# A change to a kernel

A Trainium2 kernel in raw Bass. Each change is traced through the code before it is run; then its result is given, and at the end why.

## The inputs

From the reference program:

~~~python
D_MODEL = 1024
BATCH = 1
SEQ = 256
DEPTH = 2
HEAD_DIM = 64
MEM_LEN = 256
MEM_HEADS = 4
MEM_WIDTH = MEM_HEADS * HEAD_DIM
MIX_WIDTH = D_MODEL
CONV_CH = MIX_WIDTH - MEM_WIDTH
CONV_WIDTH = 31
SWA_Q_HEADS = 12
SWA_KV_HEADS = 4
SWA_GROUP = SWA_Q_HEADS // SWA_KV_HEADS
SWA_Q_WIDTH = SWA_Q_HEADS * HEAD_DIM
SWA_KV_WIDTH = SWA_KV_HEADS * HEAD_DIM
WINDOW = 128
BLOCK = 128
D_FF_DENSE = 2816
N_EXPERTS = 8
TOP_K = 2
D_FF_EXPERT = 3584
N_EVEN = (DEPTH + 1) // 2
N_ODD = DEPTH // 2
RMS_EPS = 1e-6
LN_EPS = 1e-5
ALIBI_MAX_BIAS = 8.0
NEG_INF = -1e30
ROT_DIM = HEAD_DIM // 4
ROPE_THETA = 500000.0
DIL_GROUPS = ((128, 1), (512, 4), (2048, 16))
HEADS_PER_DIL_GROUP = 2
N_HEADS_A = len(DIL_GROUPS) * HEADS_PER_DIL_GROUP
N_HEADS_B = 6
N_HEADS_M = 4
MOBA_BLOCK = 256
MOBA_TOPK = 3
MOBA_Q_CHUNK = 32
N_MEM = 256
D_FF = 4 * D_MODEL
N_BRANCH = 3
WIDTH_A = N_HEADS_A * HEAD_DIM
WIDTH_A_OUT = HEADS_PER_DIL_GROUP * HEAD_DIM
WIDTH_B = N_HEADS_B * HEAD_DIM
def setup_inputs(seed=0):
    out = dict(first_inputs(seed))
    for name, value in second_inputs(seed + 1).items():
        if name != "x":
            out[name + "_2"] = value
    return out
def setup_inputs(seed=0):
    import zlib
    import numpy as np
    out = dict(_drawn_inputs(seed))
    spreads = {}
    factors = {'mem_norm_g': 4.192,
     'mem_k_norm_g': 8.0,
     'cv_memq_norm_g': 8.0,
     'sw_q_norm_g': 3.449,
     'sw_k_norm_g': 3.804,
     'sw_memq_norm_g': 8.0,
     'norm_mix_2': 3.961,
     'norm_mem_2': 8.0}
    for name, (base, spread) in spreads.items():
        noise = np.random.default_rng([zlib.crc32(name.encode()), seed]).standard_normal(out[name].shape)
        drawn = base * np.exp(spread * noise) if base else spread * noise
        out[name] = jnp.asarray(drawn.astype(out[name].dtype))
    for name, factor in factors.items():
        out[name] = (out[name] * factor).astype(out[name].dtype)
    return out
~~~

## The kernel

This version passes the check below. Parts that the changes do not touch are left out, as marked.

~~~python
import numpy as np
import concourse.bass as bass
from concourse import mybir
from contextlib import ExitStack
F32, F32R, I32 = mybir.dt.float32, mybir.dt.float32r, mybir.dt.int32
ACT, ALU, AX = mybir.ActivationFunctionType, mybir.AluOpType, mybir.AxisListType
P = 128
T = 2
S = T * P
D = 1024
KD = D // P
HD = 64
EPS, LN_EPS = 1e-6, 1e-5
# ... lines 14 to 20 stand in the diff
KE = FFE // P
FF2 = 4096
TURN = 8
MAXJOB = 2 * TURN + 1
SLOTS = 4
GATHER_AT = 5
DEEP = 7
LOOK = 3
QKV2 = 2560
TILES_SMX = 6
# ... lines 31 to 37 stand in the diff
PER_TURN = {k: TURN * v for k, v in PER_JOB.items()}
PER_LAYER = dict(p=PANELS_B, g=30, t=16, n=2, h=0, s=16, a=6, r=16, v=8, o=6, u=6, k=10, va=0)
SMALL = dict(mem_g=8, cvn=8, cvf=8, swn=8, swf=8, bglu=12, dww=FC * TAPS, dwb=FC, lng=FC, lnb=FC,
             memk=1, cvq=1, swmq=1, swq=1, swk=1, sinks=12, router=KD * NE, norms2=48)
CONST = dict(ident=P, tri=P, ones=P, iota=P, slope=12, low=64,
             dist=2 * S, win=2 * S, dil4=2 * S, dil16=2 * S, causal=2 * S, cosx=T * 16, sinx=T * 16)
def columns(table):
    at, out = 0, {}
# ... lines 46 to 50 left out
CO, NCO = columns(CONST)
MASKS = CO["dist"][0]
# ... lines 53 to 58 left out
    for i, (at, n) in enumerate(plan):
# ... lines 60 to 64 left out
SLOTS_MEM = [(6, 1), (8, 1)]
SLOTS_SWA = [(0, 1), (2, 1), (4, 1), (6, 1), (8, 1), (0, 1), (2, 1), (4, 1)]
SLOTS_HYB = [(6, 1), (8, 1), (0, 3), (6, 1), (8, 1), (0, 1)]
# ... lines 68 to 75 left out
def build(nc, d):
    ctx = ExitStack()
    with ctx:
        cursor = [16512]
        def sb(name, shape, dt, at=None):
            size = int(np.prod(shape[1:])) * 4
            if at is None:
                at = cursor[0]
                cursor[0] += (size + 31) // 32 * 32
            return nc.alloc_sbuf_tensor_at(name, shape, dt, offset=at)
        raw = sb("raw", [P, SLOTS, 1024], F32)
        qkT = sb("qkT", [P, 14, S], F32)
# ... lines 88 to 92 left out
        xhi = sb("xhi", [P, KD, S], F32R)
        xlo = sb("xlo", [P, KD, S], F32R)
        region = cursor[0]
# ... lines 96 to 104 left out
        z = sb("z", [P, T, QKV2], F32, region)
        gates = sb("gates", [P, T, 3 * D], F32, region + 20480)
        chi = sb("chi", [P, KD, S], F32R, region + 45056)
# ... lines 108 to 114 stand in the diff
        mkv = sb("mkv", [P, T, 512], F32)
        mkT = sb("mkT", [P, 2, S], F32)
        SMX = sb("SMX", [P, TILES_SMX, T, S], F32)
        scratch = SMX[:, :, :, :].rearrange("p a c d -> p (a c d)")
        pt_at = cursor[0]
        sb("PT", [P, 2, 2 * S], F32)
        sg = sb("sg", [P, 2, 512], F32)
        PT = sb("PT2", [P, 2, 2, 2 * S], F32, pt_at)
        bias = sb("bias", [P, 12, T, S], F32, region + 20480)
        junk = sb("junk", [P, T, D], F32, pt_at)
        att = sb("att", [P, 2, S], F32, region + 63488)
        zeros = sb("zeros", [P, 1], F32)
        nsink = sb("nsink", [P, 12], F32)
        smx_at = pt_at - TILES_SMX * T * S * 4
# ... lines 129 to 135 stand in the diff
        def norm_cols(w, back=0):
            c = 2 * ((w.n["n"] - back) % 4)
            return stat[:, c:c + T]
# ... lines 139 to 156 left out
        def sp(name, a=0, n=None):
            c, m = SM[name]
            return small[:, c + a:c + a + (m if n is None else n)]
        def co(name, a=0, n=None):
            c, m = CO[name]
            return const[:, c + a:c + a + (m if n is None else n)]
        ident = co("ident")
        mask = {k: co(k) for k in ("dist", "win", "dil4", "dil16", "causal")}
        L = [ctx.enter_context(nc.psum_tensor(f"L{i}", [P, 512], F32)) for i in range(4)]
        SC = [ctx.enter_context(nc.psum_tensor(f"SC{i}", [P, 512], F32)) for i in range(2)]
        TB = [ctx.enter_context(nc.psum_tensor(f"TB{i}", [P, 512], F32)) for i in range(2)]
        def sem(name):
            return ctx.enter_context(nc.semaphore(name))
# ... lines 170 to 176 left out
                self.free = sem(q + "free")
                self.tdone = sem(q + "tdone")
                self.thi = sem(q + "thi")
                self.tfree = sem(q + "tfree")
                self.nss = sem(q + "nss")
                self.nms = sem(q + "nms")
                self.nr = sem(q + "nr")
                self.nhn = sem(q + "nhn")
# ... lines 185 to 187 left out
                self.zrdy = sem(q + "zrdy")
                self.sdone = sem(q + "sdone")
                self.sfree = sem(q + "sfree")
# ... lines 191 to 204 left out
        A, B = Signals("a_"), Signals("b_")
        s_deep = [sem(f"s_deep{i}") for i in range(DEEP)]
        s_gf = sem("s_gf")
        s_in = [sem(f"s_in{i}") for i in range(4)]
        s_masks = sem("s_masks")
        s_mem2 = sem("s_mem2")
        s_out = sem("s_out")
        s_pre = sem("s_pre")
        s_ev = sem("s_ev")
        s_sig = sem("s_sig")
        s_diag = sem("s_diag")
# ... lines 216 to 221 stand in the diff
        s_fhi = sem("s_fhi")
        s_frdy = sem("s_frdy")
# ... lines 224 to 244 left out
        s_res = sem("s_res")
# ... lines 246 to 252 left out
        class Walk:
# ... lines 254 to 260 left out
            def at(self, kind, plus=0):
                v = self.n[kind] + plus
                return v if self.it is None else self.it * self.per[kind] + v
# ... lines 264 to 277 left out
            def mark(self, ins):
                self.n[self.key] += 1
                ins.then_inc(self.chain, 1)
                return self.at(self.key)
            def need(self, value):
                self.e.wait_ge(self.chain, value)
            def link(self, ins):
                self.need(self.mark(ins))
        def output_bank(w):
            return L[2 * ((w.n["g"] + 1) % 2) + w.n["o"] % 2]
# ... lines 288 to 293 stand in the diff
            cols = ((0, 512), (512, 1024), (1280, 1536))[c]
            n = T * (cols[1] - cols[0])
            return cols, scratch[:, 1024 * c:1024 * c + n].rearrange("p (t n) -> p t n", t=T)
        block = ctx.enter_context(nc.Block())
        @block.sync
        def _(e):
            def panels(s, source, n, first=0, it=None, per=0):
                for i in range(n):
                    p = first + i
# ... lines 303 to 313 stand in the diff
            with e.Fori(0, turns) as k:
                for i in range(SLOTS):
                    p = first + i
                    e.wait_ge(A.lo, k * SLOTS + (p + 1))
                    e.dma_start(raw[:, p % SLOTS, :], d["w1"][bass.ds(k * SLOTS + p, 1)].rearrange("a p n -> p (a n)")
                                ).then_inc(A.raw[p % SLOTS], 16)
# ... lines 320 to 355 left out
        def _(e):
            e.memset(halfneg[:, :], -0.5).then_inc(s_lnp, 1)
            e.wait_ge(s_lnp, 1)
            def power(ready, v, src, n, done):
                e.wait_ge(ready, v)
                e.tensor_tensor(src, src, halfneg[:, 0:1].to_broadcast([P, n]), ALU.pow).then_inc(done, 1)
# ... lines 362 to 364 left out
            def heads(w, nh, at=32):
                power(w.s.hms, w.at("h", 1), stat[:, at:at + T * nh], T * nh, w.s.hr)
# ... lines 367 to 376 stand in the diff
                                          ALU.mult)
                ins.then_inc(s_bias, 1)
# ... lines 379 to 381 left out
            e.wait_ge(s_masks, 16)
# ... lines 383 to 398 left out
        def _(e):
# ... lines 400 to 411 left out
            def chunk(w, np_, last):
                w.n["p"] += np_
                split_to(w, min(w.n["p"] + LOOK, last))
                w.n["g"] += 1
            def complete(w):
                e.wait_ge(w.s.used, w.at("p", SLOTS))
            def norm(w, src, ready, gain):
                squares(w, src, ready)
                turned(w, gain)
            def squares(w, src, ready):
                e.wait_ge(*ready)
                for t in range(T):
                    i = act(junk[:, t, :], src[:, t, :], ACT.Square, accum_out=norm_cols(w)[:, t:t + 1])
                i.then_inc(w.s.nss, 1)
                w.n["n"] += 1
            def turned(w, gain, out=None):
                e.wait_ge(w.s.used, w.at("p", SLOTS))
                for q in range(4):
                    turned_group(w, q, gain, out)
# ... lines 431 to 447 left out
            def head_squares(w, parts):
                e.wait_ge(*parts[0])
                for src, dst in parts[1]:
                    i = act(dst, src, ACT.Square)
                i.then_inc(w.s.hsq, 1)
                w.n["h"] += 1
            def turned_heads(w, groups):
                for dst, n, scale in groups:
                    e.wait_ge(w.s.tdone, w.at("t", 1))
                    bank = TB[w.n["t"] % 2][:, 0:n * S].rearrange("p (a s) -> p a s", s=S)
                    act(dst[:, :, 0:P], bank[:, :, 0:P], ACT.Copy, scale=scale).then_inc(w.s.thi, 1)
                    w.n["t"] += 1
# ... lines 460 to 466 left out
            def attention(w, pairs, slots):
# ... lines 468 to 510 left out
                w.n["a"] += len(pairs)
# ... lines 512 to 526 stand in the diff
                    split_to(w, w.n["p"] + LOOK - 3 + step)
                    for i in range(step * TAPS_PE // 4, (step + 1) * TAPS_PE // 4):
                        for k in (2 * c, 2 * c + 1):
# ... lines 530 to 575 stand in the diff
            for c in range(FF1 // 256):
                chunk(w, 4, last)
# ... lines 578 to 581 left out
                act(sg[:, c % 2, :], L[2 * (g % 2)][:, :], ACT.Silu).then_inc(s_silu, 1)
# ... lines 583 to 722 left out
        def _(e):
# ... lines 724 to 733 left out
            def chunk(w, np_, last):
                w.n["p"] += np_
                split_to(w, min(w.n["p"] + LOOK, last))
                e.wait_ge(w.s.used, w.at("p", SLOTS))
                e.wait_ge(w.s.free, w.at("g", 2))
                w.n["g"] += 1
                return L[2 * ((w.n["g"] - 1) % 2)], L[2 * ((w.n["g"] - 1) % 2) + 1]
            def mean_square(w):
                e.wait_ge(w.s.nss, w.at("n", 1))
                v.tensor_scalar(norm_cols(w), norm_cols(w), 1.0 / D, EPS, ALU.mult, ALU.add).then_inc(w.s.nms, 1)
                w.n["n"] += 1
            def scaled_rows(w, dst, src):
                mean_square(w)
                e.wait_ge(w.s.nr, w.n["n"])
                for t in range(T):
                    i = v.tensor_scalar(dst[:, t, :], src[:, t, :], norm_cols(w, 1)[:, t:t + 1], None, ALU.mult)
                i.then_inc(w.s.nhn, 1)
            def norm_rows(w, src, gain):
                scaled_rows(w, hn, src)
                turned(w, gain)
            def turned(w, gain, out=None):
                for q in range(4):
                    turned_group(w, q, gain, out)
# ... lines 757 to 775 left out
            def head_norm(w, sq, rows, c, n):
                head_sums(w, sq, c, n)
                head_scale(w, rows, c, n, w.n["h"] - 1)
# ... lines 779 to 787 left out
            def head_scale(w, rows, c, n, norm_index):
                e.wait_ge(w.s.hr, norm_index + 1)
                for t in range(T):
                    x = rows[:, t, :].rearrange("p (a k) -> p a k", k=HD)
                    r = stat[:, c + t * n:c + (t + 1) * n].unsqueeze(2).to_broadcast([P, n, HD])
                    i = v.tensor_tensor(x, x, r, ALU.mult)
                i.then_inc(w.s.zrdy, 1)
            def turned_heads(w, groups):
                for dst, n, scale in groups:
                    e.wait_ge(w.s.thi, w.at("t", 1))
                    bank = TB[w.n["t"] % 2][:, 0:n * S].rearrange("p (a s) -> p a s", s=S)
                    v.tensor_scalar(dst[:, :, P:S], bank[:, :, P:S], scale, None, ALU.mult).then_inc(w.s.tfree, 1)
                    w.n["t"] += 1
            def head_rows(w, groups):
                for i, (dst, n, scale) in enumerate(groups):
                    if i % 2 == 1:
                        e.wait_ge(w.s.hturn, w.at("k", i + 1))
# ... lines 805 to 811 stand in the diff
                    masks, causal, starts, _, _ = pairs[i]
# ... lines 813 to 815 left out
                    if user is not None:
                        e.wait_ge(w.s.rdone, w.at("r", r0 - w.n["r"] + plan[user][2] + 2 * len(pairs[user][0])))
                    for j in range(n):
                        for x in range(2):
                            e.wait_ge(w.s.sdone, w.at("s", x + 1))
                            tile = score_tile(at + x if n == 1 else at + 3 * x + j)
# ... lines 822 to 828 stand in the diff
                        w.n["s"] += 2
                    if n > 1:
                        e.wait_ge(w.s.sfree, w.at("s", 4))
# ... lines 832 to 862 left out
                steps = steps_of([len(x[0]) for x in pairs])
# ... lines 864 to 869 stand in the diff
                            scores(i + 2)
# ... lines 871 to 876 left out
            def plain(x, t, c):
# ... lines 878 to 893 left out
            v.memset(u[:, :, 0:PAD], 0.0).then_inc(s_pre, 1)
            v.memset(zeros[:, :], 0.0)
            e.wait_ge(s_in[0], 16)
            e.wait_ge(s_in[1], 16)
            v.tensor_scalar(nsink[:, :], sp("sinks"), -1.0, None, ALU.mult)
            for name in ("cvq", "swq", "swmq"):
                v.tensor_scalar(sp(name), sp(name), HD ** -0.5, None, ALU.mult).then_inc(s_pre, 1)
            v.tensor_copy(rhi[:, :], sp("router")).then_inc(s_pre, 1)
# ... lines 902 to 947 stand in the diff
                                               sp("bglu", 2 * c + f, 1), sg[:, 0, f * S:(f + 1) * S], ALU.add, ALU.mult)
# ... lines 949 to 983 stand in the diff
            for c in range(FF1 // 256):
                banks = chunk(w, 4, last)
# ... lines 986 to 988 left out
                e.sem_inc(A.free)
                e.sem_inc(s_act)
# ... lines 991 to 1041 left out
            R = scratch
# ... lines 1043 to 1296 left out
            for t in range(T):
# ... lines 1298 to 1308 left out
                v.tensor_scalar(mean, mean, 1.0 / D, EPS, ALU.mult, ALU.add).then_inc(s_var, 1)
                e.wait_ge(s_r, t + 1)
                v.scalar_tensor_tensor(hn[:, t, :], h[:, t, :], mean, mbuf[:, 0, :], ALU.mult, ALU.mult
                                       ).then_inc(B.nhn, 1)
# ... lines 1313 to 1319 stand in the diff
                    if before is not None:
                        before(step)
# ... lines 1322 to 1328 stand in the diff
                                i = mm(L[2 * (g % 2) + t][:, 0:width], x[:, k, row], y[:, slot, cols],
                                       start=(k == k0 and q == 0), stop=(k == k0 + n - 1 and q == 2))
# ... lines 1331 to 1334 left out
            def chunk_rows(w, lhi, llo, n, done):
                e.wait_ge(w.s.free, w.at("g", 1))
                g, first = w.n["g"], n - SLOTS
# ... lines 1338 to 1380 left out
            def turn(w, tiles):
                e.wait_ge(w.s.tfree, w.at("t", 1))
                for c, src in tiles:
                    i = tr(TB[w.n["t"] % 2][:, c:c + P], src, ident)
                i.then_inc(w.s.tdone, 1)
                w.n["t"] += 1
# ... lines 1387 to 1398 left out
            def early(w, src, ready):
                def before(panel):
                    if panel in (2, 3):
                        e.wait_ge(*ready)
                        turn_group(w, src, panel - 2)
                return before
            def late(w, src, ready):
                def before(panel):
                    if panel == 0:
                        e.wait_ge(w.s.tfree, w.at("t", 2))
                    if panel == 1:
                        e.wait_ge(*ready)
                        for q in range(2, 4):
                            turn_group(w, src, q)
# ... lines 1413 to 1421 stand in the diff
                    if i >= 4:
                        m = i // 2 - 1
                        e.wait_ge(w.s.hdve if i % 2 else w.s.hact, w.n["k"] // 2 + m)
                    for c, src in tiles:
# ... lines 1426 to 1442 stand in the diff
                        w.n["s"] += 2
                def transposes(i, j):
                    n, at, causal = len(pairs[i][0]), plan[i][0], pairs[i][1]
                    e.wait_ge(w.s.rcopy, w.at("r", 2))
                    for x in range(2):
                        tile = score_tile(at + x if n == 1 else at + 3 * x + j)
                        for kt in range(2):
                            for t in range(kt if causal else 0, T):
                                ins = tr(TB[x][:, kt * S + t * P:kt * S + (t + 1) * P], tile[:, t, kt * P:(kt + 1) * P],
# ... lines 1452 to 1469 left out
                def out_turn():
                    e.wait_ge(w.s.scaled, w.at("u", 1))
                    bank = L[2 * ((w.n["g"] + 1) % 2) + w.n["u"] % 2]
                    for t in range(T):
                        ins = tr(bank[:, S + t * P:S + (t + 1) * P], att[:, w.n["u"] % 2, t * P:(t + 1) * P], ident)
                    ins.then_inc(w.s.oturn, 1)
                    w.n["u"] += 1
                scores(0)
# ... lines 1478 to 1483 stand in the diff
                            if i + 2 < len(pairs):
# ... lines 1485 to 1492 left out
                return lambda i: e.wait_ge(w.s.ofree, w.at("o", i + 3 - len(pairs)))
            def mem_pairs(q0):
                return [([(q0 + i, mkT[:, i, :],
                           lambda x, kt, i=i: mkv[:, kt, 256 + (2 * i + x) * HD:256 + (2 * i + x + 1) * HD])], False)
                        for i in range(2)]
            e.drain().then_inc(A.used, SLOTS)
            e.drain().then_inc(A.rcopy, 2)
# ... lines 1500 to 1543 stand in the diff
            for c in range(3):
                chunk_tokens(w, xhi, xlo, FULL, before=rows if c == 0 else None)
            e.wait_ge(A.zrdy, 5)
            turn_heads(w, [[(c * S + t * P, z[:, t, base + c * P:base + (c + 1) * P]) for c in range(2) for t in range(T)]
                           for base in (0, 256, 512, 768, 1280)])
            e.wait_ge(A.hact, 3)
            e.wait_ge(A.hdve, 2)
# ... lines 1551 to 1632 left out
            e.wait_ge(s_res, 4)
# ... lines 1634 to 1636 left out
            w = Walk(e, B)
# ... lines 1638 to 1644 stand in the diff
                        e.wait_ge(w.s.tfree, w.at("t", 1))
                    ahead(panel)
                chunk_tokens(w, chi, clo, FULL, before=entry)
                rows = late(w, h, (s_res, l * 4 + 4))
                for c in range(11):
                    chunk_tokens(w, xhi, xlo, FULL, before=rows if c == 0 else None)
                e.wait_ge(B.zrdy, l + 1)
# ... lines 1652 to 1683 left out
def chunks_of(w, width=512):
    k, n = w.shape
    kp, nc_ = -(-k // 256), -(-n // 512)
    out = np.zeros((nc_, kp, P, 2, 512), w.dtype)
    for c in range(nc_):
        cols = w[:, c * 512:(c + 1) * 512]
# ... lines 1690 to 1695 stand in the diff
    return both.reshape(n // 256 * (k // 256), P, 1024)
def tiles(v):
    return v.reshape(-1, P).T
def constants():
# ... lines 1700 to 1702 left out
    rows = lambda m: m.reshape(T, P, S).transpose(1, 0, 2).reshape(P, T * S)
# ... lines 1704 to 1712 left out
        ident=np.eye(P), tri=(i[:, None] < i[None, :]), ones=np.ones((P, P)), iota=wide(i),
# ... lines 1714 to 1720 left out
def kernel(**a):
# ... lines 1722 to 1724 left out
    two = lambda g: np.concatenate([g, g]).reshape(P, 1)
    cv, sw = a["cv_w_in"][0], a["sw_w_in"][0]
# ... lines 1727 to 1733 stand in the diff
    wm = np.concatenate([x for e in range(NE) for x in (
        paired(a["sw_we_gate"][0, e], a["sw_we_up"][0, e]), chunks_of(a["sw_we_down"][0, e]))])
# ... lines 1736 to 1744 left out
        mem_g=tiles(a["mem_norm_g"]), cvn=tiles(a["cv_attn_norm_g"][0]), cvf=tiles(a["cv_ffn_norm_g"][0]),
        swn=tiles(a["sw_attn_norm_g"][0]), swf=tiles(a["sw_ffn_norm_g"][0]), bglu=tiles(a["cv_b_glu"][0]),
        dww=a["cv_dw_w"][0].reshape(TAPS, FC, P).transpose(2, 1, 0).reshape(P, FC * TAPS),
        dwb=tiles(a["cv_dw_b"][0]), lng=tiles(a["cv_ln_g"][0]), lnb=tiles(a["cv_ln_b"][0]),
        memk=two(a["mem_k_norm_g"]), cvq=two(a["cv_memq_norm_g"][0]), swmq=two(a["sw_memq_norm_g"][0]),
# ... lines 1750 to 1763 left out
~~~

## The check

Each version is built for the chip and then run in the instruction-level simulator with its race detector on. The run must end, and the outputs must be finite and agree with the reference within bounds. A version can fail by a data race, a semaphore race, a deadlock, NaN or inf, wrong values, a read of memory that it has not written, or a refusal by the build. The simulator fills memory that was never written with NaN and refuses most reads of bytes that still belong to an earlier tile. The race detector takes semaphore waits and drains, with what follows from them, as order. Queue order serves between TensorE's matmuls and transposes, except in the row-tile case below; on another engine it does not order a compute instruction's write after an earlier compute instruction's read, whatever the distance. It also counts as data races, when nothing orders them, two engines on one PSUM bank and 32-partition quadrant, reads included; two matmuls from different row tiles of one tiling mode into one bank and quadrant; and two Pool instructions in which different Q7 cores both read or both write the same 16 partitions, the cores being counted from each operand's start partition. A wait on an engine's compute instruction covers its earlier compute instructions. Most reads of SBUF or PSUM bytes last written under another tensor's name are refused, padding included.

## Change 1, to the kernel above

~~~diff
--- before.py
+++ after.py
@@ -14,7 +14,7 @@
 CONV, TAPS = 768, 31
 FC = CONV // P
 PAD = TAPS - 1
-TAPS_PE = 12
+TAPS_PE = 14
 TAPS_V = TAPS - TAPS_PE
 FF1 = 2816
 NE, FFE = 8, 3584
@@ -31,7 +31,7 @@
 TILES = TILES_SMX + 4
 BIG = 3.0e38
 FULL = [2, 2, 2, 2]
-PANELS_A = 4 + 3 * 4 + 4 + 8 + (FF1 // 256) * 4 + 2 * (FF1 // 256) + 12 + 8
+PANELS_A = 3 * 4 + 2 + 4 + 8 + (FF1 // 256) * 4 + 2 * (FF1 // 256) + 12 + 8
 PANELS_M = (FFE // 256) * 4 + 2 * (KE // 2)
 PANELS_B = 4 + 11 * 4 + 8 + 8 + 8 * 4 + 2 * 16
 PER_JOB = dict(p=PANELS_M, g=16, t=8, n=0, h=0, s=0, a=0, r=0, v=0, o=0, u=0, k=0, va=0, vd=2)
@@ -108,7 +108,7 @@
         clo = sb("clo", [P, KD, S], F32R, region + 53248)
         u = sb("u", [P, FC, PAD + S], F32, region + 20480)
         cacc = sb("cacc", [P, FC, S], F32, region + 20480 + 6912)
-        ctok = sb("ctok", [P, T, CONV], F32, region + 20480 + 13056)
+        spare = sb("spare", [P, D], F32, region + 40704)
         hn_at = cursor[0]
         hn = sb("hn", [P, T, D], F32)
         mbuf = sb("mbuf", [P, T, D], F32)
@@ -129,7 +129,7 @@
         x2hi = sb("x2hi", [P, KD, S], F32R, hn_at)
         x2lo = sb("x2lo", [P, KD, S], F32R, smx_at)
         diag = [sb(f"diag{k}", [P, TAPS_PE, P], F32, at) for k, at in enumerate(
-            (region + 45056, region + 51200, smx_at, smx_at + 6144, region + 1024, region + 11264))]
+            (region + 45056, region + 52224, region + 1024, region + 11264, region + 33536, smx_at))]
         small = sb("small", [P, NSM], F32)
         const = sb("const", [P, NCO], F32)
         stat = sb("stat", [P, 160], F32)
@@ -216,6 +216,16 @@
         s_tap = sem("s_tap")
         s_conv = sem("s_conv")
         s_ln = sem("s_ln")
+        s_xr = sem("s_xr")
+        s_mean = sem("s_mean")
+        s_cen = sem("s_cen")
+        s_lsq = sem("s_lsq")
+        s_lvar = sem("s_lvar")
+        s_dg = sem("s_dg")
+        s_rall = sem("s_rall")
+        s_lsc = sem("s_lsc")
+        s_lhi = sem("s_lhi")
+        s_llo = sem("s_llo")
         s_lnp = sem("s_lnp")
         s_silu = sem("s_silu")
         s_act = sem("s_act")
@@ -288,6 +298,8 @@
         def score_bank(w, x):
             s = w.n["s"] + x
             return SC[s % 4] if s % 4 < 2 else L[2 * (w.n["g"] % 2) + s % 4 - 2]
+        def lone_bank(w, x):
+            return L[2 * (w.n["g"] % 2) + x]
         def head_bank(i):
             return (SC if i // 2 % 2 else TB)[i % 2]
         def window_block(c):
@@ -303,11 +315,14 @@
                     v = p + 1 if it is None else it * per + (p + 1)
                     e.wait_ge(s.lo, v)
                     e.dma_start(raw[:, p % SLOTS, :], source(i)).then_inc(s.raw[p % SLOTS], 16)
+            e.dma_start(h[:, :, :], d["x"].rearrange("(t p) n -> p t n", p=P)).then_inc(s_in[2], 16)
+            panels(A, lambda i: d["w1"][i], SLOTS)
             e.dma_start(mbuf[:, :, :], d["mem"].rearrange("(t p) n -> p t n", p=P)).then_inc(s_in[3], 16)
-            e.wait_ge(s_in[3], 16)
-            first = 8
-            panels(A, lambda i: d["w1"][i], first)
-            e.wait_ge(A.nhn, 1)
+            panels(A, lambda i: d["w1"][SLOTS + i], SLOTS, SLOTS)
+            e.dma_start(const[:, MASKS:NCO], d["const"][:, MASKS:NCO]).then_inc(s_masks, 16)
+            first = 26
+            panels(A, lambda i: d["w1"][2 * SLOTS + i], first - 2 * SLOTS, 2 * SLOTS)
+            e.wait_ge(A.tdone, 9)
             e.dma_start(mbuf[:, :, :], d["mem2"].rearrange("(t p) n -> p t n", p=P)).then_inc(s_mem2, 16)
             rest = PANELS_A - first
             turns = rest // SLOTS
@@ -367,10 +382,10 @@
                 w.n["h"] += 1
             w = Walk(e, A)
             row(w)
-            heads(w, 4)
             row(w)
             heads(w, 4)
-            power(s_ln, 4, stat[:, 8:8 + T], T, s_lnp)
+            heads(w, 4)
+            power(s_ln, 1, stat[:, 8:8 + T], T, s_lnp)
             def sloped(first, end):
                 for i in range(first, end):
                     ins = e.tensor_scalar(bias[:, i].rearrange("p t s -> p (t s)"), co("dist"), co("slope", i, 1), None,
@@ -512,15 +527,27 @@
                 w.n["s"] += sum(2 * x[0] for x in pairs)
             e.dma_start(small[:, :], d["small"]).then_inc(s_in[1], 16)
             e.dma_start(const[:, 0:MASKS], d["const"][:, 0:MASKS]).then_inc(s_in[0], 16)
-            e.wait_ge(s_in[3], 16)
-            e.dma_start(const[:, MASKS:NCO], d["const"][:, MASKS:NCO]).then_inc(s_masks, 16)
-            e.dma_start(h[:, :, :], d["x"].rearrange("(t p) n -> p t n", p=P)).then_inc(s_in[2], 16)
             w = Walk(e, A, A.va)
             last = PANELS_A
             e.wait_ge(s_in[1], 16)
-            squares(w, mbuf, (s_in[3], 16))
-            split_to(w, LOOK)
-            turned(w, lambda k: sp("mem_g", k, 1))
+            e.wait_ge(s_pre, 1)
+            act(stat[:, 8:9], u[:, 0, 0:1], ACT.Square)
+            e.wait_ge(s_in[2], 16)
+            act(junk[:, 0, :], h[:, 0, :], ACT.Square, accum_out=norm_cols(w)[:, 0:1]).then_inc(w.s.nss, 1)
+            w.n["n"] += 1
+            split_to(w, 1)
+            e.wait_ge(w.s.nr, 1)
+            act(hn[:, 1, :], h[:, 1, :], ACT.Copy, scale=norm_cols(w, 1)[:, 1:2]).then_inc(s_xr, 1)
+            for q in range(4):
+                turned_group(w, q, lambda k: sp("cvn", k, 1))
+                if q < 2:
+                    split_to(w, q + 2)
+            e.wait_ge(s_in[3], 16)
+            for t in range(T):
+                i = act((mkv[:, :, :].rearrange("p t n -> p (t n)"), spare[:, :])[t], mbuf[:, t, :], ACT.Square,
+                        accum_out=norm_cols(w)[:, t:t + 1])
+            i.then_inc(w.s.nss, 1)
+            w.n["n"] += 1
             def diagonal_chunk(c):
                 w.n["p"] += 4
                 for step in range(4):
@@ -530,46 +557,33 @@
                             ins = act(diag[k][:, i, :], ident, ACT.Copy, scale=sp("dww", k * TAPS + TAPS_V + i, 1))
                 ins.then_inc(s_diag, 1)
                 w.n["g"] += 1
-            chunk(w, 4, last)
-            head_squares(w, ((s_ev, 1), [(mkv[:, :, 0:256], scratch[:, 0:512].rearrange("p (t n) -> p t n", t=T))]))
-            turned_heads(w, [(mkT, 2, sp("memk"))])
-            norm(w, h, (s_in[2], 16), lambda k: sp("cvn", k, 1))
             for c in range(3):
                 diagonal_chunk(c)
                 complete(w)
                 g = w.n["g"] - 1
-                e.wait_ge(s_ev, 1 + c)
+                if c >= 1:
+                    e.wait_ge(s_ev, c)
                 for f in range(2):
                     i = act(sg[:, 0, f * S:(f + 1) * S], L[2 * (g % 2) + 1][:, f * S:(f + 1) * S], ACT.Sigmoid,
                             bias=sp("bglu", FC + 2 * c + f, 1))
                 i.then_inc(s_sig, 1)
+            chunk(w, 2, last)
+            head_squares(w, ((s_ev, 4), [(z[:, :, 0:256], PT[:, 0, 0, :].rearrange("p (t n) -> p t n", t=T))]))
+            turned_heads(w, [(qkT[:, 0:2, :], 2, sp("cvq"))])
+            turned(w, lambda k: sp("mem_g", k, 1))
             chunk(w, 4, last)
-            head_squares(w, ((s_ev, 5), [(z[:, :, 0:256], scratch[:, 0:512].rearrange("p (t n) -> p t n", t=T))]))
-            turned_heads(w, [(qkT[:, 0:2, :], 2, sp("cvq"))])
-            for q in range(3):
-                e.wait_ge(w.s.tdone, w.at("t", 1))
-                act(ctok[:, 0, q * S:(q + 1) * S], TB[w.n["t"] % 2][:, 0:S], ACT.Copy).then_inc(w.s.thi, 1)
-                w.n["t"] += 1
-            e.wait_ge(w.s.tfree, w.at("t", 2))
-            for t in range(T):
-                i = act(hn[:, t, 0:CONV], ctok[:, t, :], ACT.Copy, accum_out=stat[:, 8 + t:9 + t])
-            i.then_inc(s_ln, 1)
-            e.wait_ge(s_ln, 2)
-            for t in range(T):
-                i = act(hn[:, t, 0:CONV], ctok[:, t, :], ACT.Square, accum_out=stat[:, 8 + t:9 + t])
-            i.then_inc(s_ln, 1)
-            for q in range(3):
-                e.wait_ge(w.s.tdone, w.at("t", 1))
-                for kk in range(2):
-                    k = 2 * q + kk
-                    m = w.mark(act(hn[:, 0, kk * S:(kk + 1) * S], TB[w.n["t"] % 2][:, kk * S:(kk + 1) * S], ACT.Silu,
-                                   scale=sp("lng", k, 1), bias=sp("lnb", k, 1)))
-                w.need(m)
-                act(chi[:, 2 * q:2 * q + 2, :], hn[:, 0, 0:512].rearrange("p (a s) -> p a s", s=S), ACT.Copy
-                    ).then_inc(w.s.thi, 1)
-                w.n["t"] += 1
-                e.wait_ge(w.s.tfree, w.at("t", 2))
+            head_squares(w, ((s_ev, 5), [(mkv[:, :, 0:256], PT[:, 0, 1, :].rearrange("p (t n) -> p t n", t=T))]))
+            turned_heads(w, [(mkT, 2, sp("memk"))])
             attention(w, [(1, False, None, 6 + i) for i in range(2)], SLOTS_MEM)
+            for c in range(3):
+                e.wait_ge(s_cen, c + 1)
+                act(u[:, 2 * c:2 * c + 2, 0:S], cacc[:, 2 * c:2 * c + 2, :], ACT.Square).then_inc(s_lsq, 1)
+            for c in range(3):
+                e.wait_ge(s_lsc, c + 1)
+                for k in (2 * c, 2 * c + 1):
+                    act(chi[:, k, :], cacc[:, k, :], ACT.Silu, scale=sp("lng", k, 1), bias=sp("lnb", k, 1))
+                    i = act(cacc[:, k, :], cacc[:, k, :], ACT.Silu, scale=sp("lng", k, 1), bias=sp("lnb", k, 1))
+                i.then_inc(s_lhi, 1)
             for c in range(2):
                 chunk(w, 4, last)
             norm(w, h, (s_h, 2), lambda k: sp("cvf", k, 1))
@@ -805,7 +819,7 @@
                         v.tensor_scalar(dst, head_bank(i)[:, 0:n * S].rearrange("p (a s) -> p a s", s=S), scale, None,
                                         ALU.mult).then_inc(w.s.hdve, 1)
                 w.n["k"] += len(groups)
-            def attention(w, pairs, slots):
+            def attention(w, pairs, slots, bank=score_bank, between=None):
                 plan = score_slots(slots)
                 r0 = w.n["r"]
                 def scores(i):
@@ -822,7 +836,7 @@
                             for t in range(T):
                                 c = score_cols(causal, t)
                                 ins = v.tensor_tensor_reduce(
-                                    out=tile[:, t, 0:c], in0=score_bank(w, x)[:, t * S:t * S + c], in1=masks[j](x, t, c),
+                                    out=tile[:, t, 0:c], in0=bank(w, x)[:, t * S:t * S + c], in1=masks[j](x, t, c),
                                     op0=ALU.add, op1=ALU.min, scale=-1.0, scalar=starts[x],
                                     accum_out=lows[:, 4 * j + 2 * x + t:4 * j + 2 * x + t + 1])
                             ins.then_inc(w.s.sfree, 1)
@@ -864,6 +878,8 @@
                 scores(0)
                 scores(1)
                 for s in range(len(steps) + 2):
+                    if between is not None:
+                        between(s)
                     if s < len(steps):
                         i, j, _ = steps[s]
                         if j == 0 and i + 2 < len(pairs):
@@ -902,46 +918,42 @@
             e.wait_ge(s_pre, 5)
             v.tensor_tensor(rlo[:, :], sp("router"), rhi[:, :].bitcast(F32), ALU.subtract).then_inc(s_pre, 1)
             last = PANELS_A
-            scaled_rows(w, hn, mbuf)
-            split_to(w, LOOK)
-            turned(w, lambda k: sp("mem_g", k, 1))
-            banks = chunk(w, 4, last)
-            for t in range(T):
-                w.link(v.tensor_copy(mkv[:, t, :], banks[t][:, :]))
-            e.sem_inc(A.free)
-            e.sem_inc(s_ev)
-            head_norm(w, scratch[:, 0:512].rearrange("p (t n) -> p t n", t=T), mkv[:, :, 0:256], 32, 4)
-            turned_heads(w, [(mkT, 2, sp("memk"))])
-            norm_rows(w, h, lambda k: sp("cvn", k, 1))
-            marks = [None, None]
-            def taps(c, begin, end):
-                for tap in range(begin, end):
-                    for f in range(2):
-                        k = 2 * c + f
-                        tapw = sp("dww", k * TAPS + tap, 1)
-                        if tap == 0:
-                            ins = v.tensor_scalar(cacc[:, k, :], u[:, k, 0:S], tapw, sp("dwb", k, 1), ALU.mult, ALU.add)
-                        else:
-                            w.need(marks[f])
-                            ins = v.scalar_tensor_tensor(cacc[:, k, :], u[:, k, tap:tap + S], tapw, cacc[:, k, :],
-                                                         ALU.mult, ALU.add)
-                        marks[f] = w.mark(ins)
-            def tapped_chunk(c):
+            e.wait_ge(s_in[2], 16)
+            w.link(v.tensor_tensor_reduce(out=junk[:, 1, :], in0=h[:, 1, :], in1=h[:, 1, :], op0=ALU.mult, op1=ALU.add,
+                                          scale=1.0, scalar=0.0, accum_out=norm_cols(w)[:, 1:2]))
+            mean_square(w)
+            split_to(w, 1)
+            e.wait_ge(w.s.nr, 1)
+            v.tensor_scalar(hn[:, 0, :], h[:, 0, :], norm_cols(w, 1)[:, 0:1], None, ALU.mult).then_inc(s_xr, 1)
+            for q in range(4):
+                turned_group(w, q, lambda k: sp("cvn", k, 1))
+                if q < 2:
+                    split_to(w, q + 2)
+            marks, ends = [None, None], [None] * 3
+            w.taps = 0
+            def taps(n):
+                for i in range(w.taps, w.taps + n):
+                    c, tap, f = i // (2 * TAPS_V), i // 2 % TAPS_V, i % 2
+                    k = 2 * c + f
+                    tapw = sp("dww", k * TAPS + tap, 1)
+                    if tap == 0:
+                        ins = v.tensor_scalar(cacc[:, k, :], u[:, k, 0:S], tapw, sp("dwb", k, 1), ALU.mult, ALU.add)
+                    else:
+                        w.need(marks[f])
+                        ins = v.scalar_tensor_tensor(cacc[:, k, :], u[:, k, tap:tap + S], tapw, cacc[:, k, :],
+                                                     ALU.mult, ALU.add)
+                    marks[f] = w.mark(ins)
+                    if tap == TAPS_V - 1:
+                        ends[c] = marks[f]
+                w.taps += n
+            def tapped_chunk(n):
                 w.n["p"] += 4
                 for i in range(4):
                     split_to(w, w.n["p"] + LOOK - 3 + i)
-                    if c >= 1:
-                        taps(c - 1, i * TAPS_V // 4, (i + 1) * TAPS_V // 4)
-                if c >= 2:
-                    add_taps(c - 2)
+                    taps(n)
                 w.n["p"] -= 4
                 return chunk(w, 4, last)
-            def add_taps(c):
-                e.wait_ge(s_tap, c + 1)
-                v.tensor_tensor(cacc[:, 2 * c:2 * c + 2, :], SC[c % 2][:, :].rearrange("p (a s) -> p a s", s=S),
-                                cacc[:, 2 * c:2 * c + 2, :], ALU.add).then_inc(s_conv, 1)
-            for c in range(3):
-                banks = tapped_chunk(c)
+            def glu(c, banks):
                 e.wait_ge(s_sig, c + 1)
                 for f in range(2):
                     i = v.scalar_tensor_tensor(u[:, 2 * c + f, PAD:PAD + S], banks[0][:, f * S:(f + 1) * S],
@@ -949,35 +961,67 @@
                 w.link(i)
                 e.sem_inc(A.free)
                 e.sem_inc(s_ev)
-            banks = tapped_chunk(3)
+            def add_taps(c):
+                e.wait_ge(s_tap, c + 1)
+                w.need(ends[c])
+                v.tensor_tensor(cacc[:, 2 * c:2 * c + 2, :], SC[c % 2][:, :].rearrange("p (a s) -> p a s", s=S),
+                                cacc[:, 2 * c:2 * c + 2, :], ALU.add).then_inc(s_conv, 1)
+            glu(0, tapped_chunk(0))
+            mean_square(w)
+            glu(1, tapped_chunk(3))
+            taps(2 * TAPS_V - 12)
+            add_taps(0)
+            glu(2, tapped_chunk(3))
+            banks = chunk(w, 2, last)
             for t in range(T):
                 w.link(v.tensor_copy(z[:, t, 0:256], banks[t][:, 0:256]))
             e.sem_inc(A.free)
             e.sem_inc(s_ev)
-            head_norm(w, scratch[:, 0:512].rearrange("p (t n) -> p t n", t=T), z[:, :, 0:256], 32, 4)
+            taps(2)
+            head_sums(w, PT[:, 0, 0, :].rearrange("p (t n) -> p t n", t=T), 32, 4)
+            taps(6)
+            head_scale(w, z[:, :, 0:256], 32, 4, 0)
+            taps(4)
             turned_heads(w, [(qkT[:, 0:2, :], 2, sp("cvq"))])
+            for q in range(4):
+                turned_group(w, q, lambda k: sp("mem_g", k, 1))
+                taps(2)
+            banks = tapped_chunk(2)
+            e.wait_ge(w.s.nr, 2)
+            for t in range(T):
+                i = v.tensor_scalar(mkv[:, t, :], banks[t][:, :], norm_cols(w, 1)[:, t:t + 1], None, ALU.mult)
+            w.link(i)
+            e.sem_inc(A.free)
+            e.sem_inc(s_ev)
+            taps(2)
+            head_sums(w, PT[:, 0, 1, :].rearrange("p (t n) -> p t n", t=T), 32, 4)
+            taps(6)
+            head_scale(w, mkv[:, :, 0:256], 32, 4, 1)
+            taps(2)
+            turned_heads(w, [(mkT, 2, sp("memk"))])
+            add_taps(1)
+            left = 6 * TAPS_V - w.taps
+            attention(w, [([plain], False, [BIG, BIG], False, 6 + i) for i in range(2)], SLOTS_MEM, lone_bank,
+                      lambda s: taps((s + 1) * left // 4 - s * left // 4))
             add_taps(2)
-            for q in range(3):
-                e.wait_ge(w.s.thi, w.at("t", 1))
-                v.tensor_copy(ctok[:, 1, q * S:(q + 1) * S], TB[w.n["t"] % 2][:, S:2 * S]).then_inc(w.s.tfree, 1)
-                w.n["t"] += 1
-            e.wait_ge(s_ln, 1)
-            w.link(v.tensor_scalar(stat[:, 8:8 + T], stat[:, 8:8 + T], 1.0 / CONV, None, ALU.mult))
-            for t in range(T):
-                i = v.tensor_scalar(ctok[:, t, :], ctok[:, t, :], stat[:, 8 + t:9 + t], None, ALU.subtract)
-            i.then_inc(s_ln, 1)
-            e.wait_ge(s_ln, 3)
-            v.tensor_scalar(stat[:, 8:8 + T], stat[:, 8:8 + T], 1.0 / CONV, LN_EPS, ALU.mult, ALU.add).then_inc(s_ln, 1)
+            e.wait_ge(s_mean, 1)
+            for c in range(3):
+                v.scalar_tensor_tensor(cacc[:, 2 * c:2 * c + 2, :], SC[1][:, 0:S].unsqueeze(1).to_broadcast([P, 2, S]),
+                                       -1.0 / CONV, cacc[:, 2 * c:2 * c + 2, :], ALU.mult, ALU.add).then_inc(s_cen, 1)
+            e.wait_ge(s_lvar, 1)
+            v.tensor_scalar(stat[:, 8:8 + T], SC[1][:, S:S + T], 1.0 / CONV, LN_EPS, ALU.mult, ALU.add).then_inc(s_ln, 1)
             e.wait_ge(s_lnp, 2)
             for t in range(T):
-                i = v.tensor_scalar(ctok[:, t, :], ctok[:, t, :], stat[:, 8 + t:9 + t], None, ALU.mult)
-            i.then_inc(s_ln, 1)
-            for q in range(3):
-                e.wait_ge(w.s.thi, w.at("t", 1))
-                v.tensor_tensor(clo[:, 2 * q:2 * q + 2, :], hn[:, 0, 0:512].rearrange("p (a s) -> p a s", s=S),
-                                chi[:, 2 * q:2 * q + 2, :].bitcast(F32), ALU.subtract).then_inc(w.s.tfree, 1)
-                w.n["t"] += 1
-            attention(w, [([plain], False, [BIG, BIG], False, 6 + i) for i in range(2)], SLOTS_MEM)
+                i = v.tensor_scalar(sg[:, 0, t * P:(t + 1) * P], ident, stat[:, 8 + t:9 + t], None, ALU.mult)
+            i.then_inc(s_dg, 1)
+            e.wait_ge(s_rall, 1)
+            for c in range(3):
+                v.tensor_tensor(cacc[:, 2 * c:2 * c + 2, :], cacc[:, 2 * c:2 * c + 2, :],
+                                SC[0][:, 0:S].unsqueeze(1).to_broadcast([P, 2, S]), ALU.mult).then_inc(s_lsc, 1)
+            for c in range(3):
+                e.wait_ge(s_lhi, c + 1)
+                v.tensor_tensor(clo[:, 2 * c:2 * c + 2, :], cacc[:, 2 * c:2 * c + 2, :],
+                                chi[:, 2 * c:2 * c + 2, :].bitcast(F32), ALU.subtract).then_inc(s_llo, 1)
             for c in range(2):
                 add_rows(w, chunk(w, 4, last), c, s_h)
             norm_rows(w, h, lambda k: sp("cvf", k, 1))
@@ -1313,7 +1357,7 @@
         @block.tensor
         def _(e):
             mm, tr = nc.tensor.matmul, nc.tensor.transpose
-            def chunk_tokens(w, lhi, llo, panels, ntok=T, width=512, k0=0, before=None):
+            def chunk_tokens(w, lhi, llo, panels, ntok=T, width=512, k0=0, before=None, pitch=512):
                 e.wait_ge(w.s.free, w.at("g", 1))
                 g, k, n = w.n["g"], k0, sum(panels)
                 for step, tiles in enumerate(panels):
@@ -1322,7 +1366,7 @@
                     e.wait_ge(w.s.lo, w.at("p", 1 + SLOTS))
                     slot = w.n["p"] % SLOTS
                     for kk in range(tiles):
-                        cols = slice(kk * 512, kk * 512 + width)
+                        cols = slice(kk * pitch, kk * pitch + width)
                         for t in range(ntok):
                             row = slice(t * P, (t + 1) * P)
                             for q, (x, y) in enumerate(((lhi, whi), (lhi, wlo), (llo, whi))):
@@ -1413,9 +1457,6 @@
                     if panel >= 2:
                         e.wait_ge(w.s.tfree, w.at("t", panel - 1))
                 return before
-            def norm(w):
-                w.n["n"] += 1
-                return turn_rows(w, hn, (w.s.nhn, w.at("n")))
             def turn_heads(w, groups):
                 e.wait_ge(w.s.tfree, w.at("t", 2))
                 for i, tiles in enumerate(groups):
@@ -1426,17 +1467,17 @@
                         ins = tr(head_bank(i)[:, c:c + P], src, ident)
                     ins.then_inc(w.s.hturn, 1)
                 w.n["k"] += len(groups)
-            def attention(w, pairs, slots):
+            def attention(w, pairs, slots, bank=score_bank, spare=2, between=None):
                 plan = score_slots(slots)
                 e.wait_ge(w.s.free, w.at("g", 2))
                 def scores(i):
                     for qp, key, _ in pairs[i][0]:
-                        e.wait_ge(w.s.sfree, w.at("s", 2))
+                        e.wait_ge(w.s.sfree, w.at("s", spare))
                         for t in range(T):
                             c = score_cols(pairs[i][1], t)
                             for x in range(2):
                                 half = slice(x * HD, (x + 1) * HD)
-                                ins = mm(score_bank(w, x)[:, t * S:t * S + c], qkT[half, qp, t * P:(t + 1) * P],
+                                ins = mm(bank(w, x)[:, t * S:t * S + c], qkT[half, qp, t * P:(t + 1) * P],
                                          key[half, 0:c], start=True, stop=True)
                                 if t == 1:
                                     ins.then_inc(w.s.sdone, 1)
@@ -1478,6 +1519,8 @@
                 scores(1)
                 steps = steps_of([len(x[0]) for x in pairs])
                 for s in range(len(steps) + 2):
+                    if between is not None:
+                        between(s)
                     if s < len(steps):
                         i, j, _ = steps[s]
                         if j == 0:
@@ -1500,44 +1543,57 @@
             e.drain().then_inc(A.pv, 2)
             w = Walk(e, A)
             e.wait_ge(s_in[0], 16)
-            chunk_tokens(w, xhi, xlo, FULL, before=norm(w))
-            e.wait_ge(A.zrdy, 1)
-            turn(w, [(c * S + t * P, mkv[:, t, c * P:(c + 1) * P]) for c in range(2) for t in range(T)])
-            rows = norm(w)
-            def taps(c):
-                e.wait_ge(s_ev, c + 2)
+            def taps(c, begin, end):
+                e.wait_ge(s_ev, c + 1)
                 e.wait_ge(s_diag, c + 1)
                 if c >= 2:
                     e.wait_ge(s_conv, c - 1)
-                for f in range(2):
-                    for i in range(TAPS_PE):
-                        tap = TAPS_V + i
-                        ins = mm(SC[c % 2][:, f * S:(f + 1) * S], diag[2 * c + f][:, i, :], u[:, 2 * c + f, tap:tap + S],
-                                 start=(i == 0), stop=(i == TAPS_PE - 1))
-                ins.then_inc(s_tap, 1)
-            chunk_features(w, before=rows)
+                for n in range(begin, end):
+                    f, i = n // TAPS_PE, n % TAPS_PE
+                    tap = TAPS_V + i
+                    ins = mm(SC[c % 2][:, f * S:(f + 1) * S], diag[2 * c + f][:, i, :], u[:, 2 * c + f, tap:tap + S],
+                             start=(i == 0), stop=(i == TAPS_PE - 1))
+                if end == 2 * TAPS_PE:
+                    ins.then_inc(s_tap, 1)
+            chunk_features(w, before=turn_rows(w, hn, (s_xr, 2)))
+            chunk_features(w)
+            taps(0, 0, 2 * TAPS_PE)
+            chunk_features(w)
+            chunk_tokens(w, xhi, xlo, [4, 4], width=256, pitch=256)
+            taps(1, 0, TAPS_PE)
+            e.wait_ge(A.zrdy, 1)
+            turn(w, [(c * S + t * P, z[:, t, c * P:(c + 1) * P]) for c in range(2) for t in range(T)])
+            chunk_tokens(w, xhi, xlo, FULL, before=turn_rows(w, mbuf, (s_in[3], 16)))
+            taps(1, TAPS_PE, 2 * TAPS_PE)
+            e.wait_ge(A.zrdy, 2)
+            turn(w, [(c * S + t * P, mkv[:, t, c * P:(c + 1) * P]) for c in range(2) for t in range(T)])
+            taps(2, 0, 8)
+            e.wait_ge(w.s.tfree, w.at("t", 2))
+            placed = attention(w, mem_pairs(0), SLOTS_MEM, lone_bank, 4,
+                               lambda s: taps(2, 8 + s * (2 * TAPS_PE - 8) // 4, 8 + (s + 1) * (2 * TAPS_PE - 8) // 4))
+            ones = co("ones")
+            e.wait_ge(s_conv, 2)
+            for k in range(FC):
+                if k == 4:
+                    e.wait_ge(s_conv, 3)
+                ins = mm(SC[1][:, 0:S], ones, cacc[:, k, :], start=(k == 0), stop=(k == FC - 1))
+            ins.then_inc(s_mean, 1)
+            for c in range(3):
+                e.wait_ge(s_lsq, c + 1)
+                for k in (2 * c, 2 * c + 1):
+                    for t in range(T):
+                        ins = mm(SC[1][:, S + t:S + t + 1], u[:, k, t * P:(t + 1) * P], ones[:, 0:1],
+                                 start=(k == 0 and t == 0), stop=(k == FC - 1 and t == T - 1), skip_group_check=True)
+            ins.then_inc(s_lvar, 1)
+            e.wait_ge(s_dg, 1)
+            for t in range(T):
+                ins = mm(SC[0][:, t * P:(t + 1) * P], ones, sg[:, 0, t * P:(t + 1) * P], start=True, stop=True)
+            ins.then_inc(s_rall, 1)
             for c in range(2):
-                chunk_features(w)
-                taps(c)
-            chunk_tokens(w, xhi, xlo, FULL, width=256)
-            taps(2)
-            e.wait_ge(A.zrdy, 2)
-            turn(w, [(c * S + t * P, z[:, t, c * P:(c + 1) * P]) for c in range(2) for t in range(T)])
-            for q in range(3):
-                e.wait_ge(s_conv, q + 1)
-                turn(w, [(t * S + kk * P, cacc[:, 2 * q + kk, t * P:(t + 1) * P]) for kk in range(2) for t in range(T)])
-            e.wait_ge(s_ln, 5)
-            for q in range(3):
-                turn(w, [(kk * S + t * P, ctok[:, t, (2 * q + kk) * P:(2 * q + kk + 1) * P])
-                         for kk in range(2) for t in range(T)])
-            e.wait_ge(w.s.tfree, w.at("t", 2))
-            placed = attention(w, mem_pairs(0), SLOTS_MEM)
-            for c in range(2):
-                chunk_tokens(w, chi, clo, FULL, before=lambda i: placed(1) if i == 3 else None)
-            rows = norm(w)
+                chunk_tokens(w, chi, clo, FULL, before=lambda i: placed(1) if i == 3 else e.wait_ge(s_llo, i + 1))
+            rows = turn_rows(w, hn, (A.nhn, 1))
             for c in range(FF1 // 256):
                 chunk_features(w, before=rows if c == 0 else None)
-            w.n["n"] += 1
             chunk_tokens(w, fhi, flo, [2] * (FF1 // 256), before=lambda i: e.wait_ge(s_frdy, i + 1))
             chunk_tokens(w, fhi, flo, [2] * (FF1 // 256), before=early(w, h, (s_h, 3)))
             rows = late(w, h, (s_h, 4))
@@ -1638,7 +1694,7 @@
             for l in range(2):
                 w.layer(l)
                 e.wait_ge(s_par, l + 1)
-                rows, ahead = turn_rows(w, mbuf, (A.nhn, 4)), early(w, h, (s_res, l * 4 + 3 + (l == 0)))
+                rows, ahead = turn_rows(w, mbuf, (A.nhn, 2)), early(w, h, (s_res, l * 4 + 3 + (l == 0)))
                 def entry(panel):
                     rows(panel)
                     if panel == 3:
@@ -1690,6 +1746,8 @@
         for i in range(k // P):
             out[c, i // 2, :, i % 2, 0:cols.shape[1]] = cols[i * P:(i + 1) * P]
     return out.reshape(nc_ * kp, P, 1024)
+def narrow(w):
+    return w.reshape(2, 4, P, 256).transpose(0, 2, 1, 3).reshape(2, P, 1024)
 def paired(a, b):
     k, n = a.shape
     both = np.stack([x.reshape(k // 256, 2, P, n // 256, 256).transpose(3, 0, 2, 1, 4) for x in (a, b)], axis=4)
@@ -1727,7 +1785,7 @@
     order = [x + 3 * y + 6 * g for g in range(2) for x in range(3) for y in range(2)]
     sw = np.concatenate([sw[:, i * HD:(i + 1) * HD] for i in order] + [sw[:, 768:]], 1)
     w1 = np.concatenate([
-        chunks_of(a["w_mem_kv"]), paired(cv[:, 0:CONV], cv[:, CONV:2 * CONV]), chunks_of(cv[:, 2 * CONV:]),
+        paired(cv[:, 0:CONV], cv[:, CONV:2 * CONV]), narrow(cv[:, 2 * CONV:]), chunks_of(a["w_mem_kv"]),
         chunks_of(a["cv_w_out"][0]), paired(a["cv_w_gate"][0], a["cv_w_up"][0]), chunks_of(a["cv_w_down"][0]),
         chunks_of(sw), chunks_of(np.concatenate([a["sw_w_out"][0][h * HD:(h + 1) * HD] for p in SWA_PAIRS for h in p]
                                                 + [a["sw_w_out"][0][768:]]))])
~~~

### Trace

1. The hunks in order.
- `TAPS_PE` goes 12→14, so `TAPS_V` = 17 and a `diag` is 7168 B.
- `PANELS_A` goes 114→112.
- `ctok` is removed; `spare` is placed at region+40704.
- The `diag` addresses move.
- Ten semaphores are added, `s_xr` to `s_llo`.
- `lone_bank` puts scores in `L`.
- Sync: loads of `h` and the masks move here, `first` = 26, and `mem2` waits on `A.tdone` 9.
- Pool: row, row, heads, heads, `s_ln` 1.
- Scalar: `cvn` norm first, `mbuf` squares into `mkv`/`spare`, head squares into `PT`, new LayerNorm on `cacc`.
- Vector: `attention` gains `bank` and `between`; taps are interleaved; LayerNorm reads `SC[1]` and `SC[0]`.
- Tensor: `pitch` added, `norm` removed, new order, LayerNorm sums by matmul, `A.nhn` 1 and 2.
- Host: `narrow`, new order of `w1`.

2. Do the new placements overlap live bytes? Offsets from region:
- `diag2` 1024–8192 and `diag3` 11264–18432 sit beside `z[:, t, 0:256]` at 0–1024 and 10240–11264.
- `u` 20480–27344, `cacc` 27392–33536, `diag4` 33536–40704, `spare` 40704–44800.
- `diag0` 45056–52224, `diag1` 52224–59392.
- `diag5` takes 7168 of the 12288 B of `SMX`.

These are disjoint. `chi` tiles 6 and 7 (51200–53248) cover parts of `diag0` and `diag1`. Those are read by `taps(0, 0, 28)`, which TensorE issues long before the attention matmuls that feed these tiles. `score_tile` is left out. No cursor allocation grows.

3. Panel counts. 12+2+4+8+44+22+12+8 = 112. The `w1` order is paired (12), `narrow` (2), `w_mem_kv` (4), which matches TensorE's three `chunk_features`, `[4, 4]` and `FULL`. `narrow` puts k-tile 4a+kk at columns kk·256, and `pitch=256` reads the same columns. `rest` = 86 gives 21 turns and remainder 2; before, 106 gave 26 turns and remainder 2. The lines that send the remainder are left out.

4. Can `mem2` overwrite `mbuf` early? `tdone` counts 4 (`cvn`), 1 (`z`) and 4 (`mbuf`), so 9 is the last `mbuf` transpose. ScalarE's squares of `mbuf` give `nss` 2. VectorE waits for it in the second `mean_square(w)` and later raises `zrdy` 1. TensorE waits for that before the `mbuf` turns. Both readers precede the DMA.

5. First norm. ScalarE writes `junk[:, 0]` and column 0, then `nss` = 1. VectorE links its own reduce into column 1, and `mean_square` waits for `nss` 1. Pool's row gives `nr` 1. Each engine scales one row of `hn`, and TensorE waits on `(s_xr, 2)`, which needs both. `sg` lies at pt_at+4096, on `junk[:, 1]`; ScalarE writes it after `wait_ge(w.s.nr, 1)`, which follows VectorE's write. `PT[:, 0, 0]` and `PT[:, 0, 1]` lie in `junk[:, 0]` and are written under `PT2` before `head_sums` reads them. The scratch write to `mkv` is covered by `nss` 2 before VectorE fills `mkv`.

6. Counters. `s_ev` is 1–3 from `glu`, 4 from `z` and 5 from `mkv`. The waits `s_ev, c`, `c + 1`, 4 and 5 match these. `A.nhn` loses its two first increments, so 3→1 and 4→2 agree. `s_ln` has one increment and one wait for 1. `s_lnp` reaches 2 after the power.

7. Vector taps, 102 in all.
- 12 + 22 = 34 finishes c=0 before `add_taps(0)`.
- 12 more gives 46; these read `u` tiles 2 and 3, after `glu(1)`.
- 2+6+4 gives 58, the four turned groups give 66, `tapped_chunk(2)` gives 74, and 2+6+2 gives 84.
- c=1 ends at 68, so `ends[1]` exists at `add_taps(1)`. c=2 starts after `glu(2)`.
- `left` = 18. With two steps the loop makes four trips of 4, 5, 4 and 5.

On TensorE `taps(2)` runs 0–8, then 13, 18, 23, 28, and raises `s_tap` 3. It writes `SC[0]` after `s_conv` 1. `lone_bank` keeps the scores off `SC`, and `spare` = 4 makes the second pair wait for `sfree` 6. The initial value of `sfree` is left out. The printed waits show no cycle here.

8. Mean. TensorE writes `SC[1][:, 0:S]` after `s_conv` 2, which is `add_taps(1)`'s read of that bank, and reads tiles 4 and 5 after `s_conv` 3. VectorE waits for `s_mean` 1 and issues three `scalar_tensor_tensor` instructions, each reading `SC[1][:, 0:S]` and raising `s_cen` to 1, 2 and 3. One PSUM input each is legal. ScalarE's overwrite of `u` follows `s_cen`, and so follows all taps on both engines.

9. Is the variance matmul kept off `SC[1]` while VectorE reads it? For c=0 ScalarE does `e.wait_ge(s_cen, c + 1)` with value 1, squares, and raises `s_lsq` to 1. TensorE does `e.wait_ge(s_lsq, c + 1)` with value 1 and writes `SC[1][:, S + t:S + t + 1]` on all 128 partitions. That chain covers only VectorE's c=0 read. The reads for c=1 and c=2 have no wait on these matmuls, and the matmuls have none on them. Likewise TensorE's c=1 matmuls are unordered with VectorE's c=2 read. The columns differ (256–257 against 0–255), but the Trainium skill, "PSUM — Partial Sum Buffer", states that two engines on one bank and quadrant collide even at disjoint columns. The check counts this case as a data race. The pair is unordered on every schedule.

10. Accumulation flags of that group. `start` is set only at k=0, t=0. It clears the bank's bits, so the first write to column 257 overwrites and the later ones add. The mean's data stays readable. The values are sound.

11. Scale. `s_lvar`, `s_ln`, `s_lnp` and `s_dg` form one chain. The `SC[0]` matmuls follow `add_taps(2)` through `s_conv` 3. VectorE reads `SC[0]` after `s_rall`. Each link has its wait.

12. Neighbours on ScalarE. `act(chi[:, k, :], cacc[:, k, :], ACT.Silu, ...)` reads `cacc[:, k, :]`. The next line, `act(cacc[:, k, :], cacc[:, k, :], ACT.Silu, ...)`, writes the same bytes. No `mark`, `need` or drain is printed between them, and the check does not take ScalarE's queue order as ordering a write after a read. This is a second unordered pair, for k = 0 to 5. The definition of `act` is left out.

13. Output projection. Panels 0–2 wait for `s_llo` 1, 2 and 3, and each follows the matching `s_lhi`. `chi` and `clo` tiles 0–5 are therefore written before TensorE reads them, and panel 3 keeps `placed(1)`.

14. Weighing. Space, counts and names hold in the printed lines, and no deadlock or illegal operand shows ahead of the LayerNorm. Two unordered pairs remain. The first met is the `SC[1]` bank conflict of step 9, between TensorE's variance matmuls and VectorE's centring reads, and it rests wholly on printed waits. The write after read on `cacc` in step 12 comes next. Both are data races, the second only likely so, and the forecast is that the race detector stops the run at the LayerNorm.

Verdict before the run: it fails with a data race (chance of passing: 4 in 100).

### Result

The version failed with a data race.

~~~text
PsumBankConflict: PSUM bank conflict (core 0): PE WRITE(SC1) and the earlier DVE READ(SC1) both use PSUM bank 5, partitions 0-31, and nothing orders them: the earlier instruction is DVE instruction #206 and engine PE is only synchronized with DVE instructions through #204.
Prior Instruction I-14266 : DVE TensorScalarPtr out=[dt.float32@cacc_70_set+1024:[[1536, 128], [1, 512]]] in=[dt.float32@SC1_set:[[512, 128], [0, 2], [1, 256]], -0.0013020833333333333, dt.float32@cacc_70_set+1024:[[1536, 128], [1, 512]]] op0=AluOpType.mult reverse0=False op1=AluOpType.add reverse1=False apply_transpose=False is_tensor_scalar_addr=False is_scalar_tensor_tensor=True is_tensor_tensor_scan=False negate_second_output=False  update:S[s_cen]++1
Current Instruction I-21618 :  PE Matmult wait:S[s_lsq]>=1 out=[dt.float32@SC1_set+256:[[512, 128], [1, 1]]] in=[dt.float32@const_94_set+256:[[3212, 128], [1, 1]], dt.float32@u_69_set:[[1716, 128], [1, 128]]] start_tensor_calc=True stop_tensor_calc=False tile_size=(128, 128) tile_position=(0, 0) 
~~~

## Trying a fix

Step 9 found this fault: the PE Matmult waiting on s_lsq>=1 writes SC1 column 256, while DVE #206, a later centring read of columns 0-255, is uncovered because PE knows DVE only through #204. TensorE is to wait for `s_cen` 3; step 12's slip on `cacc` likely needs a completion wait.

~~~diff
--- before.py
+++ after.py
@@ -582,5 +582,7 @@
                 e.wait_ge(s_lsc, c + 1)
                 for k in (2 * c, 2 * c + 1):
-                    act(chi[:, k, :], cacc[:, k, :], ACT.Silu, scale=sp("lng", k, 1), bias=sp("lnb", k, 1))
+                    i = act(chi[:, k, :], cacc[:, k, :], ACT.Silu, scale=sp("lng", k, 1), bias=sp("lnb", k, 1))
+                w.link(i)
+                for k in (2 * c, 2 * c + 1):
                     i = act(cacc[:, k, :], cacc[:, k, :], ACT.Silu, scale=sp("lng", k, 1), bias=sp("lnb", k, 1))
                 i.then_inc(s_lhi, 1)
@@ -1579,4 +1581,5 @@
                 ins = mm(SC[1][:, 0:S], ones, cacc[:, k, :], start=(k == 0), stop=(k == FC - 1))
             ins.then_inc(s_mean, 1)
+            e.wait_ge(s_cen, 3)
             for c in range(3):
                 e.wait_ge(s_lsq, c + 1)
~~~

All three centring reads precede the first variance matmul, and they need only `s_mean`, so no cycle arises. On ScalarE `w.link` waits for both reads of `cacc` before either overwrite; its chain served the removed `w.mark` there. `s_lhi` keeps its three increments. The remaining risk is a later fault hidden behind this one, such as Pool's left-out wait before it writes `bias` over `cacc`. Chance of passing: 77 in 100.

The patched version passed the check.

The run confirms that waiting for `s_cen` 3 clears the bank conflict; the patched version was not run on a chip. This cures the fault, giving up only the overlap between the variance matmuls and the later centring reads; ScalarE's squares still wait for `s_cen` one chunk at a time. Putting the sums and their reader in `SC[0]` was another place. The run does not show that `cacc` "needs a completion wait", as the try says. `w.link` was not tested alone, so the run does not tell whether it is needed or is excess order.

## Why change 1 failed

The rule, from the message and the Trainium skill, "PSUM — Partial Sum Buffer": two engines may not use one bank and quadrant unordered, even at disjoint columns. Before the change ScalarE's `accum_out` formed the variance, so TensorE wrote no sums beside VectorE's reads; `s_tap` and `s_conv` guarded the taps. A chip would be harmed when accesses overlap (not run): `PSUM_COLLISION`, status 1004, wrong data for colliding reads.

The trace in hindsight. Step 9 decided it, naming the bank, the waits and the unordered reads.

Step 12's "a second unordered pair" is neither shown nor refuted. It rests on the left-out definition of `act`, the first run stopped at the bank conflict, and the patched version changed both places at once. Step 14's "Two unordered pairs remain" and "Both are data races" rest on the same ground; the runs bear out one.

Steps 3 and 7 rested on left-out lines: the remainder panels, the number of attention steps, the start value of `sfree`. The patched version leaves them as they were and passes, which settles those doubts for the simulator. The forecast's worry about Pool's `bias` did not come true either.

To carry over. When a matmul output is placed in spare columns of a PSUM bank and quadrant that another engine reads in several instructions, check that the matmul's wait chain reaches the last of those reads, not only the first; disjoint columns give no protection.
